# A change to a kernel

A Trainium2 kernel in raw Bass. Each change is traced through the code before it is run; then its result is given, and at the end why.

## The inputs

From the reference program:

~~~python
D_MODEL = 1024
BATCH = 1
SEQ = 512
DEPTH = 1
NSA_HEADS = 8
NSA_KV_GROUPS = 2
NSA_HEAD_DIM = 64
CMP_BLOCK = 32
CMP_STRIDE = 16
CMP_HIDDEN = 128
SEL_BLOCK = 64
SEL_TOPK = 8
WINDOW = 512
Q_BLOCK = 128
GLA_HEADS = 4
GLA_DK = 64
GLA_DV = 128
GLA_CHUNK = 64
GLA_LOWRANK = 16
GLA_TAU = 16.0
D_FF = 2816
EPS = 1e-6
NEG_INF = -1e30
FORCE = 1e9
NSA_Q_W = NSA_HEADS * NSA_HEAD_DIM
NSA_KV_W = NSA_KV_GROUPS * NSA_HEAD_DIM
GLA_K_W = GLA_HEADS * GLA_DK
GLA_V_W = GLA_HEADS * GLA_DV
D_MIX = NSA_Q_W + GLA_V_W
IN_SPLITS = (NSA_Q_W, NSA_KV_W, NSA_KV_W, NSA_KV_W, NSA_KV_W, NSA_KV_W, NSA_KV_W, NSA_HEADS * 3, GLA_K_W, GLA_K_W, GLA_V_W, GLA_V_W, GLA_LOWRANK)
D_IN_PROJ = sum(IN_SPLITS)
D_POOL = D_MODEL
POOL_GROUPS = 4
POOL_GROUP_DIM = D_POOL // POOL_GROUPS
POOL_WINDOWS = (2, 4, 8, 16)
D_MLSTM = D_MODEL
MLSTM_HEADS = 4
HEAD_DIM = D_MLSTM // MLSTM_HEADS
N_DIRS = 2
CONV_WIDTH = 5
CHUNK = 128
N_BRANCHES = 2
NEG_INIT = -1e30
_drawn_inputs = setup_inputs
def setup_inputs(seed=0):
    out = dict(first_inputs(seed))
    for name, value in second_inputs(seed + 1).items():
        if name != "x":
            out[name + "_2"] = value
    return out
def setup_inputs(seed=0):
    import zlib
    import numpy as np
    out = dict(_drawn_inputs(seed))
    spreads = {}
    factors = {'ffn1_norm': 3.915,
     'nsa_pe_k': 64.0,
     'nsa_pe_v': 32.961,
     'gla_norm': 21.793,
     'ffn2_norm': 5.996,
     'conv_qk_b_2': 8.0,
     'b_igate_2': 51.494,
     'nsa_w1_k': 5.354,
     'nsa_w2_k': 5.082}
    for name, (base, spread) in spreads.items():
        noise = np.random.default_rng([zlib.crc32(name.encode()), seed]).standard_normal(out[name].shape)
        drawn = base * np.exp(spread * noise) if base else spread * noise
        out[name] = __import__('jax').numpy.asarray(drawn.astype(out[name].dtype))
    for name, factor in factors.items():
        out[name] = (out[name] * factor).astype(out[name].dtype)
    return out
~~~

## The kernel

This version passes the check below. Parts that the changes do not touch are left out, as marked.

~~~python
from contextlib import ExitStack
import concourse.bass as bass
import numpy as np
from concourse import mybir
F32 = mybir.dt.float32
F32R = mybir.dt.float32r
I32 = mybir.dt.int32
ALU = mybir.AluOpType
ACT = mybir.ActivationFunctionType
AX = mybir.AxisListType
P = 128
T = 512
D = 1024
DC = D // P
# ... lines 15 to 34 left out
MTILES = 23
# ... lines 36 to 49 left out
U_PROJ = U_FFN1 + FFN_UNITS
U_MIXOUT = U_PROJ + MTILES
U_FFN2 = U_MIXOUT + DC
V_UNITS = DC // 2
U_VALUES = (U_FFN2 + FFN_UNITS, U_FFN2 + FFN_UNITS + V_UNITS + 1)
# ... lines 55 to 62 left out
U_OUT = U_PA + 2 * DC
NUNITS = U_OUT + DC
# ... lines 65 to 94 left out
def build(nc, dram, out):
    with ExitStack() as ctx:
# ... lines 97 to 104 left out
        w_raw = sb("w_raw", [P, 2, D])
        w_hi = sb("w_hi", [P, 2, D], F32R)
        w_lo = sb("w_lo", [P, 2, D], F32R)
# ... lines 108 to 256 left out
        w_hi_done, w_lo_done = sem("w_hi_done"), sem("w_lo_done")
# ... lines 258 to 335 left out
            return s if d == 0 else NCH - 1 - s
        def stream(c):
            return hn_lo_done, c + 1
        def raw(n):
            return lambda c: (raw_lo_done, DC * n + c + 1)
        STREAM_BANKS = (5, 7)
        OPENING_BANKS = (4, 6, 0, 1, 2, 3, 0, 1)
        NM_BANKS, IN_BANKS = (7, 3), (4, 5)
        def head_bank(j, core):
            return j % 2 if core else OPENING_BANKS[j]
        def values_of(c, p):
            return v_aug[:, c, bass.ds(p * VW, VW)]
        def values_out_of(tt, half):
            return v_aug[:, tt, 2 * half * VW:(2 * half + 2) * VW].rearrange("p (h d) -> p h d", h=2)[:, :, 0:MD]
        def project_bank(u):
            return 2 + (u if u < 4 else u % 2)
        block = ctx.enter_context(nc.Block())
        def unit(c, per=0, i=0):
            assert per % 2 == 0
            return c + per * i, c // 2 + per // 2 * i, c % 2
        @block.sync
        def _(sp):
            def stream(c):
                sp.dma_start(x[:, c:c + 2, :], dram["x"][c * P:(c + 2) * P, :].rearrange("(a p) t -> p a t", p=P)
                             ).then_inc(x_in[c // 2], 16)
            def weights(u):
                sp.dma_start(w_raw[:, u, :], dram["units"][u]).then_inc(raw_full[u], 16)
            stream(0)
            weights(0)
            weights(1)
            stream(2)
            stream(4)
            stream(6)
            sp.dma_start(const[:, FIRST_CONST:], dram["const"][:, FIRST_CONST:]).then_inc(rest_in, 16)
            with sp.Fori(1, (NUNITS + 1) // 2) as i:
                for slot in range(2):
                    sp.wait_ge(w_lo_done, 2 * i + slot - 1)
                    sp.dma_start(w_raw[:, slot, :],
                                 dram["units"][bass.ds(2 * i + slot, 1)].rearrange("u p n -> p (u n)")
                                 ).then_inc(raw_full[slot], 16)
            for n, (tt, half) in enumerate(PIECES):
                if n in POOL_ADDS:
                    sp.wait_ge(x_out_pool, POOL_ADDS.index(n) + 1)
                else:
                    sp.wait_ge(x_out, DVE_ADDS.index(n) + 1)
                sp.dma_start(out[tt * P:(tt + 1) * P, half * T:(half + 1) * T], scr[:, n, :]).then_inc(out_sem, 16)
            sp.wait_ge(out_sem, 16 * len(PIECES))
        @block.gpsimd
        def _(pool):
            def tail(u, slot):
                pool.wait_ge(w_hi_done, u + 1)
                nc.gpsimd.tensor_tensor(w_lo[:, slot, :], w_raw[:, slot, :], w_hi[:, slot, :].bitcast(F32),
                                        ALU.subtract).then_inc(w_lo_done, 1)
            def tails(first, end):
                if first % 2:
                    tail(first, 1)
                    first += 1
                with pool.Fori(first // 2, end // 2) as i:
                    for slot in range(2):
                        tail(2 * i + slot, slot)
                if end % 2:
                    tail(end - 1, 0)
            tails(U_FFN1, U_MIXOUT + 2)
            v, t, y = c_sum[:, 16:32], c_max[:, 16:32], g_col[:, :]
            pool.wait_ge(gsq_done, GH * TT)
            nc.gpsimd.tensor_scalar(v, y, 1.0 / GDV, EPS, ALU.mult, ALU.add).then_inc(mean_sq, 1)
            pool.wait_ge(root_bits, 1)
            nc.gpsimd.tensor_scalar(y, y, 2.0 ** -65 / 1.48, None, ALU.mult).then_inc(root_step, 1)
            for n in range(3):
                pool.wait_ge(root_step, 4 * n + 1)
                nc.gpsimd.tensor_tensor(t, y, v, ALU.mult).then_inc(root_step, 1)
                pool.wait_ge(root_step, 4 * n + 2)
                nc.gpsimd.tensor_tensor(t, t, y, ALU.mult).then_inc(root_step, 1)
                pool.wait_ge(root_step, 4 * n + 3)
                nc.gpsimd.tensor_scalar(t, t, -0.5, 1.5, ALU.mult, ALU.add).then_inc(root_step, 1)
                pool.wait_ge(root_step, 4 * n + 4)
                nc.gpsimd.tensor_tensor(y, y, t, ALU.mult).then_inc(root_step, 1)
            pool.wait_ge(root_step, 13)
            for tt in range(TT):
                own = o_tok[:, tt, :].rearrange("p (h d) -> p h d", h=GH)
# ... lines 416 to 422 stand in the diff
        @block.tensor
        def _(pe):
            def tile_unit(un, bank, hi, lo, chunks=None, first=0, amid=None):
                u, _, slot = un
                pe.wait_ge(w_lo_done, u + 1)
                for n in range(DC):
                    k = (first + n) % DC
                    if chunks is not None:
                        pe.wait_ge(*chunks(k))
                    if amid is not None and n == 1:
                        amid()
                    whi, wlo = w_hi[:, slot, k * P:(k + 1) * P], w_lo[:, slot, k * P:(k + 1) * P]
                    nc.tensor.matmul(ps[:, bank, :], whi, hi[:, k, :], start=(n == 0), stop=False)
                    nc.tensor.matmul(ps[:, bank, :], whi, lo[:, k, :], start=False, stop=False)
                    mm = nc.tensor.matmul(ps[:, bank, :], wlo, hi[:, k, :], start=False, stop=(n == DC - 1))
                mm.then_inc(unit_done, 1)
            def first_pair(chunks):
                def high(u, k):
                    whi = w_hi[:, u, k * P:(k + 1) * P]
                    nc.tensor.matmul(ps[:, 4 + u, :], whi, h_hi[:, k, :], start=(k == 0), stop=False)
                    return nc.tensor.matmul(ps[:, 4 + u, :], whi, h_lo[:, k, :], start=False, stop=False)
                def low(u, k, stop=False):
                    return nc.tensor.matmul(ps[:, 4 + u, :], w_lo[:, u, k * P:(k + 1) * P], h_hi[:, k, :], start=False,
                                            stop=stop)
                for u in range(2):
                    pe.wait_ge(w_hi_done, u + 1)
                    for k in range(2):
                        pe.wait_ge(*chunks(k))
                        high(u, k)
                pe.wait_ge(w_lo_done, 1)
                for k in range(2, DC - 1):
                    if k == 4:
                        low(0, 0)
                        low(0, 1)
                    pe.wait_ge(*chunks(k))
                    high(0, k)
                    low(0, k)
                    high(1, k)
                    if k >= 5:
                        pe.wait_ge(w_lo_done, 2)
                        low(1, k)
                pe.wait_ge(*chunks(DC - 1))
                high(0, DC - 1)
                low(0, DC - 1, True).then_inc(unit_done, 1)
                high(1, DC - 1)
                for k in (0, 1, 2, 3, 4, DC - 1):
                    mm = low(1, k, k == DC - 1)
                mm.then_inc(unit_done, 1)
            def add_squares(bank, col, squares, first, last):
                for q in range(TT):
                    mm = nc.tensor.matmul(ps[:, bank, col + q:col + q + 1], squares[:, q * P:(q + 1) * P], ones[:, 0:1],
                                          start=(first and q == 0), stop=last, skip_group_check=True)
                return mm
            def spread_columns(bank, columns):
                for q in range(TT):
                    mm = nc.tensor.matmul(ps[:, bank, q * P:(q + 1) * P], columns[:, q:q + 1].to_broadcast([P, P]),
                                          ident, start=True, stop=True)
                return mm
            def column_sums(n):
                pe.wait_ge(sqsum_done, n + 1)
                if n == 0:
                    pe.wait_ge(small_in, 16)
                    pe.wait_ge(param_in, 16)
                bank = 5 if n == 3 else 0
                mm = add_squares(bank, 0, scr[:, 0, :], True, True)
                if n == 3:
                    mm = add_squares(bank, TT, r_row, False, True)
                mm.then_inc(ssq_done, 1)
            def row_of_roots(n):
                pe.wait_ge(rstd_done, n + 1)
                spread_columns(6 if n == 3 else 1, r_col).then_inc(spread_done, 1)
            def ffn(u0, n, norm_of):
                def pair(i, first=False):
                    for f in range(2):
                        pe.wait_ge(hid_done, FT * n + 2 * i + f + 1)
                        for m in range(2):
                            opening = first and f == m == 0
                            if first and norm_of == 0 and f == 0:
                                if m == 0:
                                    first_pair(raw(0))
                            else:
                                tile_unit(unit(u0 + 2 * f + m, 4, i), 4 + 2 * f + m, h_hi, h_lo,
# ... lines 505 to 512 left out
                def down(un, kp, half, start=False, stop=False):
                    u, _, slot = un
                    pe.wait_ge(w_lo_done, u + 1)
# ... lines 516 to 521 left out
                    for kk, dd in order:
                        at, (mv_hi, mv_lo) = (kk * 4 + dd) * P, moving[kk]
                        acc = ps[:, half * 4 + dd, :]
                        nc.tensor.matmul(acc, w_hi[:, slot, at:at + P], mv_hi, start=start and kk == 0, stop=False)
                        nc.tensor.matmul(acc, w_hi[:, slot, at:at + P], mv_lo, start=False, stop=False)
                        mm = nc.tensor.matmul(acc, w_lo[:, slot, at:at + P], mv_hi, start=False,
# ... lines 528 to 531 left out
                ud = u0 + 2 * FT
# ... lines 533 to 781 left out
            def to_stream(u0, n, hi, lo, ready):
                def two(i, chunks=None):
                    for j in range(2):
                        pe.wait_ge(x_done, DC * n + 2 * i + j - 1)
                        tile_unit(unit(u0 + j, 2, i), 2 + j, hi, lo, chunks if j == 0 else None, first=HPG)
# ... lines 787 to 792 left out
            def head_values(half):
                for n in range(V_UNITS):
                    u, _, slot = unit(U_VALUES[half] + n)
                    pe.wait_ge(w_lo_done, u + 1)
                    for kk in range(2):
# ... lines 798 to 800 left out
                        for tt in range(TT):
# ... lines 802 to 807 left out
                            nc.tensor.matmul(acc, h_hi[:, k, tok], w_hi[:, slot, at], start=(k == 0), stop=False)
                            nc.tensor.matmul(acc, h_lo[:, k, tok], w_hi[:, slot, at], start=False, stop=False)
                            mm = nc.tensor.matmul(acc, h_hi[:, k, tok], w_lo[:, slot, at], start=False, stop=(k == DC - 1))
# ... lines 811 to 917 left out
            def pooled():
# ... lines 919 to 935 left out
                for n in range(2):
                    u, _, slot = unit(U_MIX2 + n)
                    pe.wait_ge(w_lo_done, u + 1)
                    if n:
                        pe.wait_ge(ev_done, EV_POOL + 2 * DC + 2)
                    for g in range(2):
                        for dt in range(2):
                            for ck in range(2):
# ... lines 944 to 947 left out
                                whi, wlo = w_hi[:, slot, at:at + P], w_lo[:, slot, at:at + P]
# ... lines 949 to 953 left out
            def output():
# ... lines 955 to 960 left out
                for k, tt, half, part in pieces:
                    u, _, slot = unit(U_OUT + k)
                    if tt == 0 and half == 0:
                        if part == "high":
                            pe.wait_ge(w_hi_done, u + 1)
                            pe.wait_ge(m_lo_done, k + 1)
                        else:
                            pe.wait_ge(w_lo_done, u + 1)
# ... lines 969 to 972 left out
                    if part == "high":
                        nc.tensor.matmul(acc, m_hi[:, k, tok], w_hi[:, slot, at], start=(k == 0), stop=False)
                        nc.tensor.matmul(acc, m_lo[:, k, tok], w_hi[:, slot, at], start=False, stop=False)
                        continue
                    mm = nc.tensor.matmul(acc, m_hi[:, k, tok], w_lo[:, slot, at], start=False, stop=(k == DC - 1))
# ... lines 978 to 984 left out
            to_stream(U_MIXOUT, 2, Joined(o_hi, h_hi), Joined(o_lo, h_lo),
                      lambda k: (o_lo_done, k + 2) if k < HPG else (go_lo, k - HPG + 1))
            ffn(U_FFN2, 1, 2)
# ... lines 988 to 1000 left out
        def _(act):
            def head(un):
                u, turn, slot = un
                act.wait_ge(raw_full[slot], 16 * (turn + 1))
                act.wait_ge(unit_done, u - 1)
                nc.scalar.activation(w_hi[:, slot, :], w_raw[:, slot, :], ACT.Copy).then_inc(w_hi_done, 1)
# ... lines 1007 to 1037 left out
            def ffn(u0, n, norm_of, gain):
                def pair(i, first=False):
                    for f in range(2):
                        if not (first and f):
                            head(unit(u0 + 2 * f + 2, 4, i))
                        if first and f == 0:
                            head(unit(u0 + 3))
                            root(norm_of)
                            head(unit(u0 + 4))
# ... lines 1047 to 1049 left out
                        if not (first and f == 0):
                            head(unit(u0 + 2 * f + 3, 4, i))
# ... lines 1052 to 1057 left out
                ud = u0 + 2 * FT
# ... lines 1059 to 1206 left out
            def to_stream(u0, n, gain):
                for c in range(DC - 1):
                    head(unit(u0 + c + 2))
# ... lines 1210 to 1212 left out
                act.wait_ge(unit_done, u0 + DC)
                for c in range(HPG, DC):
                    raw_head(n, c, gain)
                head(unit(u0 + DC + 1))
# ... lines 1217 to 1412 left out
            def first_head(u):
                act.wait_ge(raw_full[u], 16)
                nc.scalar.activation(w_hi[:, u, :], w_raw[:, u, :], ACT.Copy).then_inc(w_hi_done, 1)
# ... lines 1416 to 1429 left out
            to_stream(U_MIXOUT, 2, "g_ffn2")
            act.wait_ge(both_done, 1)
            ffn(U_FFN2, 1, 2, "both")
# ... lines 1433 to 1442 left out
        def _(dve):
            chain = Chain(dve, dve_chain)
            def raw_tail(n, c, gain):
                dve.wait_ge(raw_hi_done, DC * n + c + 1)
                nc.vector.scalar_tensor_tensor(h_lo[:, c, :], x[:, c, :], weight(gain, c), h_hi[:, c, :].bitcast(F32),
                                               ALU.mult, ALU.subtract).then_inc(raw_lo_done, 1)
# ... lines 1449 to 1472 left out
            def ffn(u0, n, norm_of, gain):
# ... lines 1474 to 1476 left out
                with dve.Fori(0, FT // 2) as i:
                    chain.enter(i, 2)
                    for f in range(2):
                        dve.wait_ge(unit_done, u0 + 4 * i + 2 * f + 1)
                        nc.vector.tensor_tensor(silu[:, f, :], ps[:, 4 + 2 * f, :], r_row[:, :], ALU.mult
                                                ).then_inc(scaled_done, 1)
                        dve.wait_ge(unit_done, u0 + 4 * i + 2 * f + 2)
# ... lines 1484 to 1489 left out
                        nc.vector.tensor_tensor(hid_lo[:, at, :].rearrange("p a t -> p (a t)"), hid[:, f, :],
                                                hid_hi[:, at, :].rearrange("p a t -> p (a t)").bitcast(F32),
                                                ALU.subtract).then_inc(hid_lo_done, 1)
                    chain.leave(FT // 2)
                for half in range(2):
                    for d in range(4 * half, 4 * half + 4):
                        if d % 4 < 3:
                            dve.wait_ge(down_done, 6 * n + 3 * half + d % 4 + 1)
                        else:
                            dve.wait_ge(unit_done, u0 + 2 * FT + (half + 1) * (FT // 2))
# ... lines 1500 to 1517 left out
            def beside_projections():
# ... lines 1519 to 1536 left out
                for m in range(2):
                    s = [gtmp[:, 4 * m + k, :] for k in range(4)]
                    dve.wait_ge(gln_done, m + 1)
                    chain.link(nc.vector.scalar_tensor_tensor(s[2], s[0], 0.0, s[1], ALU.min, ALU.subtract))
                    nc.vector.tensor_tensor_scan(s[3], c_("keep"), s[2], 0.0, ALU.mult, ALU.add).then_inc(b_done, 1)
                take(7, 8)
                for m in range(2):
# ... lines 1544 to 1547 left out
                    nc.vector.tensor_tensor(s[2].rearrange("p (n c) -> p n c", c=GC), last, b3, ALU.subtract
# ... lines 1549 to 1585 left out
                nc.vector.tensor_tensor(sc3, sc3, rep_(c_max[:, :]), ALU.subtract).then_inc(cexp_ready, 1)
# ... lines 1587 to 1630 left out
            def attention():
# ... lines 1632 to 1644 left out
                def tail_of(j):
                    dve.wait_ge(o_hi_done, j + 1)
                    nc.vector.tensor_tensor(o_lo[:, j, :], ps[:, PV_BANK, :], o_hi[:, j, :].bitcast(F32),
                                            ALU.subtract).then_inc(o_lo_done, 1)
                def linear_mask(tt):
                    dve.wait_ge(a_ready, tt + 1)
                    if tt:
                        dve.wait_ge(i_used, tt)
                    nc.vector.copy_predicated(intra[:, :, :, :],
                                              c_("gmask").bitcast(I32).unsqueeze(1).unsqueeze(1).to_broadcast([P, 2, 2, P]),
                                              ps[:, HALF_BANK:HALF_BANK + 2, 0:O_AT].rearrange("p e (m t) -> p e m t", m=2)).then_inc(a_done, 1)
                def linear_state(n):
                    dve.wait_ge(add_ready, n + 2 if n % 2 and n < T // GC - 2 else n + 1)
                    if n >= 1:
                        dve.wait_ge(state_done, n)
                    if n >= 2:
                        dve.wait_ge(a_used, n - 1)
                    for m in range(2):
                        at = n % 2 * 2 * GDV + m * GDV
                        new, add = state[:, m, (n + 1) % 2, :], ps[:, ADD_BANK, at:at + GDV]
                        if n == 0:
                            ins = nc.vector.tensor_copy(new, add)
                        else:
                            end = n * GC + GC - 1
                            ins = nc.vector.scalar_tensor_tensor(new, state[:, m, n % 2, :], decay[:, m, end:end + 1], add,
                                                                 ALU.mult, ALU.add)
                    ins.then_inc(state_done, 1)
                def linear_copy(tt):
                    dve.wait_ge(a_used, 2 * tt + 1)
                    nc.vector.tensor_copy(o_tok[:, tt, :].rearrange("p (e d) -> p e d", e=2),
                                          ps[:, HALF_BANK:HALF_BANK + 2, O_AT:T]).then_inc(o_copied, 1)
                def linear_out(tt):
                    dve.wait_ge(go_turned, tt + 1)
                    dve.wait_ge(gr_done, GH)
                    own = gated_v[:, :, tt * P:(tt + 1) * P]
                    nc.vector.scalar_tensor_tensor(own, ps[:, GO_BANKS[tt], :].rearrange("p (h t) -> p h t", h=GH), p_("g_gla"), own,
                                                   ALU.mult, ALU.mult).then_inc(go_done, 1)
                def linear_tail(h):
                    dve.wait_ge(go_hi, h + 1)
                    nc.vector.tensor_tensor(h_lo[:, 4 + h, :], gated_v[:, h, :], h_hi[:, 4 + h, :].bitcast(F32), ALU.subtract
                                            ).then_inc(go_lo, 1)
                def linear(n):
                    tt, step = (n - 1) // LIN_SLOTS, (n - 1) % LIN_SLOTS
                    if 1 <= n <= TT * LIN_SLOTS:
                        if step == 0:
                            linear_mask(tt)
                        elif step == 1:
                            if tt:
                                linear_state(2 * tt - 1)
                            linear_state(2 * tt)
                        else:
                            linear_copy(tt)
                    elif n == TT * LIN_SLOTS + 1:
                        dve.wait_ge(mean_sq, 1)
                        nc.vector.tensor_scalar(g_col[:, :].bitcast(I32), c_sum[:, 16:32].bitcast(I32), 1, 0x7FFFFFFF,
                                                ALU.logical_shift_right, ALU.bitwise_xor).then_inc(root_bits, 1)
                    elif GO_SLOT <= n < GO_SLOT + TT:
                        linear_out(n - GO_SLOT)
                negative(1)
                for n in range(NBATCH):
                    finish(n)
                    if n == 0:
                        take(22, 23)
                    if n % PER_J == 2 and n > 2:
                        tail_of(n // PER_J - 1)
                    if n + 2 < NBATCH:
                        negative(n + 2)
                    if n % PER_J == 1 and n // PER_J < HPG - 1:
                        biases(n // PER_J + 1)
                    linear(n)
                for h in range(GH):
                    linear_tail(h)
                tail_of(HPG - 1)
            def to_stream(u0, n, gain):
                for c in range(DC):
                    dve.wait_ge(unit_done, u0 + c + 1)
                    nc.vector.tensor_tensor(x[:, c, :], ps[:, 2 + c % 2, :], x[:, c, :], ALU.add).then_inc(x_done, 1)
                    if c < HPG:
                        raw_tail(n, c, gain)
                    if 1 <= c < DC - 1:
# ... lines 1725 to 1730 stand in the diff
                    dve.wait_ge(hn_lo_done, c - 1)
                nc.vector.scalar_tensor_tensor(ps[:, STREAM_BANKS[c % 2], :], x[:, c, :], g_both[:, c:c + 1], ps[:, 6, :],
                                               ALU.mult, ALU.mult).then_inc(hn_done, 1)
            def stream_rest(c):
                dve.wait_ge(hn_hi_done, c + 1)
                nc.vector.tensor_tensor(n_lo[:, c, :], ps[:, STREAM_BANKS[c % 2], :], n_hi[:, c, :].bitcast(F32), ALU.subtract
                                        ).then_inc(hn_lo_done, 1)
            def first_stream():
                nc.vector.memset(v_aug[:, :, :].rearrange("p c (h d) -> p c h d", h=MH)[:, :, :, MD:VW], 1.0)
                nc.vector.memset(qk_pad[:, :, 0:CONV // 2], 0.0)
                nc.vector.memset(qk_pad[:, :, CONV // 2 + T:], 0.0)
                inverse_of_both()
                dve.wait_ge(r_row_done, 4)
                stream_part(0)
                stream_part(1)
                dve.wait_ge(unit_done, U_GATES + 1)
                nc.vector.tensor_tensor(rows_of[3], ps[:, 4, :], r_row[:, :], ALU.mult).then_inc(gates_out, 1)
                for c in range(2, DC):
                    stream_rest(c - 2)
                    stream_part(c)
                stream_rest(DC - 2)
                stream_rest(DC - 1)
            def gates():
                fwd, bwd = slice(0, 32), slice(32, 64)
                z, b, a, cm, lf = (rows_of[k] for k in (0, 5, 3, 1, 4))
                dve.wait_ge(row_l, 1)
                dve.wait_ge(rows_in, 16)
                chain.link(nc.vector.scalar_tensor_tensor(a[64:128], z[64:128], 0.0, cm[64:128], ALU.min, ALU.subtract))
                chain.link(nc.vector.tensor_copy(lf[0:64], a[64:128]))
                keep, reset = rows_of[6], rows_of[7]
                nc.vector.tensor_tensor_scan(b[fwd], keep[fwd], lf[fwd], 0.0, ALU.mult, ALU.add)
                chain.link(nc.vector.tensor_tensor_scan(b[bwd, ::-1], keep[bwd, ::-1], lf[bwd, ::-1], 0.0,
                                                        ALU.mult, ALU.add))
                chain.link(nc.vector.tensor_tensor(a[0:64], z[0:64], b[0:64], ALU.subtract))
                nc.vector.tensor_tensor_scan(cm[fwd], reset[fwd], a[fwd], NEG, ALU.add, ALU.max)
                chain.link(nc.vector.tensor_tensor_scan(cm[bwd, ::-1], reset[bwd, ::-1], a[bwd, ::-1], NEG,
                                                        ALU.add, ALU.max))
            def row_ends():
                fwd, bwd = slice(0, 32), slice(32, 64)
                b, a, cm = (rows_of[k] for k in (5, 3, 1))
                bl, cl, mb, ma, kp = (edge[:, k, :] for k in range(5))
                for src, dst in ((b, bl), (cm, cl)):
                    nc.vector.tensor_copy(dst[fwd], src[fwd, MC - 1::MC])
                    nc.vector.tensor_copy(dst[bwd, ::-1], src[bwd, 0::MC])
                chain.link(nc.vector.memset(mb[:, 0:1], NEG))
                for s in range(NCH):
                    one = slice(s, s + 1)
                    chain.link(nc.vector.tensor_tensor(ma[:, one], cl[:, one], mb[:, one], ALU.max))
                    if s + 1 < NCH:
                        chain.link(nc.vector.tensor_tensor(mb[:, s + 1:s + 2], bl[:, one], ma[:, one], ALU.add))
                nc.vector.tensor_tensor(kp, mb, ma, ALU.subtract).then_inc(edge_done, 1)
                def chunks(v, r):
                    return v[r].rearrange("p (c t) -> p c t", c=NCH)
                def spread(v, r):
                    return (v[r, ::-1] if r is bwd else v[r]).unsqueeze(2).to_broadcast([32, NCH, MC])
                for r in (fwd, bwd):
                    ins = nc.vector.tensor_tensor(chunks(raw_m, r), chunks(cm, r), spread(mb, r), ALU.max)
                chain.link(ins)
                for r in (fwd, bwd):
                    nc.vector.tensor_tensor(chunks(raw_i, r), spread(mb, r), chunks(raw_m, r), ALU.subtract)
                    nc.vector.tensor_tensor(chunks(rows_of[2], r), chunks(a, r), spread(ma, r), ALU.subtract)
                chain.link(nc.vector.tensor_tensor(raw_f, b[0:64], raw_m, ALU.add))
                nc.vector.tensor_scalar(raw_f, raw_f, -1.0, 88.0, ALU.mult, ALU.min)
                nc.vector.tensor_scalar(raw_m, raw_m, -1.0, None, ALU.mult).then_inc(row_args, 1)
            def lay_edges():
                dve.wait_ge(edge_exp, 1)
                own = ident[0:64, 0:64].rearrange("p (d r) -> p d r", d=2)[:, :, 0:MH].unsqueeze(3).to_broadcast([64, 2, MH, NCH])
                nc.vector.tensor_tensor(keep_bc[0:64, :].rearrange("p (d h c) -> p d h c", d=2, h=MH), own,
                                        edge[:, 4, :].unsqueeze(1).unsqueeze(1).to_broadcast([64, 2, MH, NCH]), ALU.mult
                                        ).then_inc(edge_laid, 1)
            def row_columns():
                dve.wait_ge(row_exp, 1)
                for row, raw in ((row_m, raw_m), (row_i, raw_i)):
                    nc.vector.tensor_tensor(row[64:P, :], raw, row[0:64, :].bitcast(F32), ALU.subtract)
                for n, (dst, bank) in enumerate(((a_tok, 5), (wk_tok, 6), (floor_tok, 4))):
                    dve.wait_ge(tokrow_ready, n + 1)
                    nc.vector.tensor_copy(dst[:, :, :].rearrange("p c r -> p (c r)"), ps[:, bank, 0:NCH * 64])
                dve.wait_ge(tokrow_ready, 4)
                nc.vector.tensor_copy(keep_bc[:, :], ps[:, 7, 0:2 * MH * NCH]).then_inc(tokrow_done, 1)
                dve.wait_ge(tokrow_done, 1)
            def mlstm(h, units=True, core=True):
# ... lines 1812 to 1904 left out
                def y_tail():
                    for e in range(2):
                        dve.wait_ge(y_hi_done, 2 * p + e + 1)
                        at = bass.ds(2 * p + e, 1)
                        nc.vector.tensor_tensor(y_lo[:, at, :].rearrange("p a t -> p (a t)"), yb[:, e, :],
                                                y_hi[:, at, :].rearrange("p a t -> p (a t)").bitcast(F32), ALU.subtract
# ... lines 1911 to 1943 left out
            def merge_a():
                with dve.Fori(0, DC // 2) as i:
                    chain.enter(i, 2)
                    for j in range(2):
# ... lines 1948 to 1954 left out
                        nc.vector.tensor_tensor(m_lo[:, at, :], merged[:, at, :], m_hi[:, at, :].bitcast(F32),
                                                ALU.subtract).then_inc(m_lo_done, 1)
                    chain.leave(DC // 2)
            def pooled():
# ... lines 1959 to 1961 left out
                def tail(c, first):
                    dve.wait_ge(y_hi_done, first + c + 1)
                    nc.vector.tensor_tensor(y_lo[:, c, :], scr[:, c, :], y_hi[:, c, :].bitcast(F32), ALU.subtract
                                            ).then_inc(y_lo_done, 1)
                for c in range(DC):
# ... lines 1967 to 1978 left out
                    nc.vector.tensor_tensor(scr[:, c, :], scr[:, c, :], u[:, 8:8 + T], ALU.subtract).then_inc(pool_done, 1)
# ... lines 1980 to 2022 left out
            to_stream(U_MIXOUT, 2, "g_ffn2")
# ... lines 2024 to 2026 left out
            ffn(U_FFN2, 1, 2, "both")
# ... lines 2028 to 2080 left out
def layout(i):
# ... lines 2082 to 2113 left out
    assert units.shape[0] == NUNITS, (units.shape, NUNITS)
# ... lines 2115 to 2155 left out
~~~

## The check

Each version is built for the chip and then run in the instruction-level simulator with its race detector on. The run must end, and the outputs must be finite and agree with the reference within bounds. A version can fail by a data race, a semaphore race, a deadlock, NaN or inf, wrong values, a read of memory that it has not written, or a refusal by the build. The simulator fills memory that was never written with NaN and refuses most reads of bytes that still belong to an earlier tile.

## Change 1, to the kernel above

~~~diff
--- before.py
+++ after.py
@@ -416,7 +416,9 @@
                 pool.wait_ge(o_copied, tt + 1)
                 nc.gpsimd.tensor_tensor(own, own, g_col[:, tt * GH:(tt + 1) * GH].unsqueeze(2).to_broadcast([P, GH, GDV]), ALU.mult
                                         ).then_inc(go_scaled, 1)
-            tails(U_MIXOUT + 2, NUNITS)
+            tails(U_MIXOUT + 2, U_FFN2 + 1)
+            pool.wait_ge(w_lo_done, U_FFN2 + 2)
+            tails(U_FFN2 + 2, NUNITS)
             for n in POOL_ADDS:
                 pool.wait_ge(sum_done, n + 1)
                 nc.gpsimd.tensor_tensor(sum_piece(n), sum_piece(n), x_piece(n), ALU.add).then_inc(x_out_pool, 1)
@@ -1725,6 +1727,10 @@
                         add_square(n, c)
                 for c in range(HPG, DC):
                     raw_tail(n, c, gain)
+                u, _, slot = unit(u0 + DC + 1)
+                dve.wait_ge(w_hi_done, u + 1)
+                nc.vector.tensor_tensor(w_lo[:, slot, :], w_raw[:, slot, :], w_hi[:, slot, :].bitcast(F32), ALU.subtract
+                                        ).then_inc(w_lo_done, 1)
                 add_square(n, DC - 1)
             def stream_part(c):
                 if c >= 2:
~~~

### Trace

1. The diff in order.
 - Pool: `tails(U_MIXOUT + 2, NUNITS)` becomes `tails(U_MIXOUT + 2, U_FFN2 + 1)`, a wait `w_lo_done >= U_FFN2 + 2`, then `tails(U_FFN2 + 2, NUNITS)`.
 - DVE `to_stream`: after the last `raw_tail`, a wait on `w_hi_done`, then a subtract from `w_raw` and `w_hi` into `w_lo`, which increments `w_lo_done`.

2. The numbers. FT is 2816/128 = 22. The `ffn` indices (`ud = u0 + 2 * FT`, last down wait `u0 + 2 * FT + FT`) give 66 units. `first_pair` uses units 0 and 1 as the first ones, so U_FFN1 = 0, U_PROJ = 66, U_MIXOUT = 66 + 23 = 89 and U_FFN2 = 97. The moved unit is `u0 + DC + 1` = 98, in slot 0.

3. Does Pool skip exactly one unit? `tails(91, 98)`: 91 is odd, so `tail(91, 1)`; the loop runs i = 46 to 48, giving 92 to 97; the end is even, so nothing trails. Then comes the wait for 99. `tails(99, NUNITS)` begins with `tail(99, 1)` and its loop starts at i = 50. Only unit 98 is missing, and DVE makes it. The counts agree.

4. Is the new DVE instruction legal and its data written? Both inputs are SBUF tensors over all 128 partitions, so they start in one quadrant, and the output is SBUF. `w_raw[:, 0, :]` of unit 98 arrives by DMA; Act's `head` waits on `raw_full[slot]`, writes `w_hi`, then increments `w_hi_done` to 99, which DVE awaits. The old contents of `w_lo` slot 0 belong to unit 96; `head(98)` waits `unit_done >= 97`, so its matmuls are finished. The operands are sound.

5. Could it hang? Act reaches `head(unit(u0 + DC + 1))` after `unit_done >= 97` and the raw heads; DVE has already issued the `x` additions those need. The DMA of unit 98 waits for `w_lo_done >= 97`, which is the tail of 96 and precedes Pool's new wait. Pool then waits for 99, from its own 97 tail plus DVE's increment. No cycle appears in the printed lines.

6. `w_lo_done` now has two incrementing engines. Pool's tail of 97 should bring it to 98, DVE's tail of 98 to 99. Is DVE's increment ordered after Pool's for 97? DVE's gate is `w_hi_done >= 99`, which comes from Act.
 - `head(98)` waits `raw_full[0]`. The sync queue issued that DMA after `w_lo_done >= 97`, meaning the tail of 96.
 - It waits `unit_done >= 97`, meaning unit 96 is finished.
 - Act's earlier `head(97)` is what Pool's tail of 97 waits for; Act itself does not wait for that tail.

 DVE's own preceding waits printed for `to_stream` are `unit_done` up to 97 and `raw_hi_done`. None of them includes Pool's tail of 97. PE waits for that tail in unit 97, but DVE does not wait for unit 97 before the new instruction.

7. What follows when Pool is late: the counter is 97, Pool's tail of 97 is pending, DVE finishes 98 and makes it 98. PE's `pe.wait_ge(w_lo_done, u + 1)` for u = 97 is then met by the wrong increment, and its matmuls would read `w_lo` slot 1 while Pool still writes it. The sync queue has the same trouble: for unit 99 it waits `2 * 49 + 1 - 1` = 98, then overwrites `w_raw` slot 1 that Pool's tail may still be reading. The Trainium skill's architecture page says engines run in parallel and synchronize only through semaphores, so likely timing does not supply the missing edge.

8. Does Pool's new wait help? It puts Pool's tails of 99 onward after both increments, so later counts are unambiguous. It does not hold DVE back, so the 97/98 pair stays open.

9. Weighing: slots, operands and progress hold. The fault is the unordered pair of increments on `w_lo_done`, one by Pool for 97 and one by DVE for 98, with waits for 98 on PE and the sync queue that either can meet. The memory overlaps are consequences of it and need a late Pool; the ambiguity is present on every schedule. The few unprinted lines of Act's `to_stream` and of `add_square` could hold an edge, but nothing printed gives one. The forecast is a semaphore race.

Verdict before the run: it fails with a semaphore race (chance of passing: 10 in 100).

### Result

The version failed with a semaphore race.

~~~text
SemaphoreRace: DVE (I-7402) increments semaphore 157:w_lo_done from 98 to 99 and is not ordered after SP (I-8728)'s wait for it >= 98, which can be met by Pool (I-175) (incremented it to 98) and also by this update: on hardware the wait may pass after either.
~~~

## Trying a fix

Steps 6 and 7 found this fault: DVE (I-7402) makes the increment of `w_lo_done` from 98 to 99 for unit 98, Pool (I-175) the one to 98, and SP (I-8728) waits for 98. DVE must first wait for `w_lo_done >= u`, 98, which orders it after Pool's increment.

~~~diff
--- before.py
+++ after.py
@@ -1729,4 +1729,5 @@
                     raw_tail(n, c, gain)
                 u, _, slot = unit(u0 + DC + 1)
+                dve.wait_ge(w_lo_done, u)
                 dve.wait_ge(w_hi_done, u + 1)
                 nc.vector.tensor_tensor(w_lo[:, slot, :], w_raw[:, slot, :], w_hi[:, slot, :].bitcast(F32), ALU.subtract
~~~

Only Pool's increments can meet DVE's new wait for 98, so DVE's increment follows every increment that the waits of SP and PE for 98 count. Pool's wait for 99 already orders what follows. The new risk is a deadlock, but Pool's tail of 97 needs only `w_hi_done >= 98` from `head(97)`, which Act reaches without unit 98. Left-out lines keep a small risk of a second fault. Chance of passing: 91 in 100.

The patched version passed the check.

The pass confirms that the added wait closes the reported race and causes no deadlock in the simulator; the patched version was not run on a chip. It is a cure and keeps DVE's subtract for unit 98, but gives up its overlap with Pool's tail of 97. The forecast's "needs only `w_hi_done >= 98`" is too narrow: that tail also follows Pool's earlier instructions, with their waits such as `pool.wait_ge(o_copied, tt + 1)`.

## Why change 1 failed

An increment that a wait for a count did not count is safe when it is ordered after the wait or after the increments that the wait counted. Before the change Pool alone incremented `w_lo_done`, in unit order, so its own order supplied this. After it, DVE's increment for unit 98 was ordered neither after SP's wait for 98 nor after Pool's increment for unit 97.

A chip would be exposed as well (not run): the Trainium skill's architecture page says engines run in parallel and synchronize only through semaphores. If Pool were late, SP could overwrite `w_raw` slot 1 and PE could read `w_lo` slot 1 during Pool's subtract.

The trace in hindsight. The forecast before the first run was right, and by the real cause; steps 6 and 7 decided it. The message names SP's wait; PE's wait in step 7 is equally open in the code, but the message does not name it. The patched version orders DVE's increment for both.

The numbers in steps 2 and 3 hold on a recount: 89 + 8 = 97, `tails(91, 98)` ends at unit 97, and unit 98 lies in slot 0. Step 2's unit offsets rest partly on left-out definitions, inferred from `first_pair` and the `down` waits.

Step 9 left open that unprinted lines might hold an ordering edge; the result settles that none does.

To carry over. When one item of a counted series moves to a second engine that increments the same semaphore, check each wait for a lower count: the second engine's increment must be ordered, by its own wait or through other engines, after that wait or after the increments that the wait counted. A wait for the preceding count on the second engine is one way to get this. A wait placed on the first engine orders only what that engine does afterwards and, through that, what other engines do after waiting for it.
